# A change to a kernel

A Trainium2 kernel in Tile for eight cores. Each change is traced through the code before it is run; then its result is given, and at the end why.

## The inputs

From the reference program:

~~~python
D_MODEL = 1024
BATCH = 1
SEQ = 512
DEPTH = 1
N_HEADS = 8
HEAD_DIM = 64
ATTN_WIDTH = N_HEADS * HEAD_DIM
MOBA_BLOCK = 256
MOBA_TOPK = 3
Q_CHUNK = 128
POOL_WINDOWS = (2, 4, 8, 16)
N_POOL_GROUPS = len(POOL_WINDOWS)
POOL_WIDTH = D_MODEL // 2
POOL_GROUP_IN = POOL_WIDTH // N_POOL_GROUPS
POOL_GROUP_OUT = D_MODEL // N_POOL_GROUPS
N_BRANCHES = 2
IN_PROJ_WIDTH = 3 * ATTN_WIDTH + POOL_WIDTH + N_BRANCHES * D_MODEL
N_EXPERT_GROUPS = 4
EXPERTS_PER_GROUP = 8
N_EXPERTS = N_EXPERT_GROUPS * EXPERTS_PER_GROUP
TOP_K_INNER = 2
EXPERT_HIDDEN = 256
N_ADA = 6
EPS = 1e-6
kernel_name = "hybrid_moba_pool_hiermoe_adaln"
_drawn_inputs = setup_float32
def setup_float32(seed: int = 0) -> dict:
    key = jax.random.key(0)
    ks = jax.random.split(key, 24)
    f32 = jnp.float32
    L, D = DEPTH, D_MODEL
    def nrm(k, shape, s):
        return jax.random.normal(k, shape, f32) * s
    return {
        "x": nrm(ks[0], (BATCH, SEQ, D), 1.0),
        "c": nrm(ks[1], (BATCH, D), 1.0),
        "w_ada": nrm(ks[2], (L, D, N_ADA * D), 0.5 * D ** -0.5),
        "b_ada": nrm(ks[3], (L, N_ADA * D), 0.01),
        "norm1": 1.0 + nrm(ks[4], (L, D), 0.05),
        "w_in": nrm(ks[5], (L, D, IN_PROJ_WIDTH), D ** -0.5),
        "q_norm": 1.0 + nrm(ks[6], (L, HEAD_DIM), 0.05),
        "k_norm": 1.0 + nrm(ks[7], (L, HEAD_DIM), 0.05),
        "w_attn_up": nrm(ks[8], (L, ATTN_WIDTH, D), ATTN_WIDTH ** -0.5),
        "w_pool": nrm(ks[9], (L, N_POOL_GROUPS, POOL_GROUP_IN, POOL_GROUP_OUT), POOL_GROUP_IN ** -0.5),
        "pool_scale": 1.0 + nrm(ks[10], (L, D), 0.1),
        "w_out": nrm(ks[11], (L, D, D), D ** -0.5),
        "norm2": 1.0 + nrm(ks[12], (L, D), 0.05),
        "w_router_g": nrm(ks[13], (L, D, N_EXPERT_GROUPS), D ** -0.5),
        "b_router_g": nrm(ks[14], (L, N_EXPERT_GROUPS), 0.01),
        "w_router_e": nrm(ks[15], (L, D, N_EXPERTS), D ** -0.5),
        "b_router_e": nrm(ks[16], (L, N_EXPERTS), 0.01),
        "w1": nrm(ks[17], (L, N_EXPERT_GROUPS, EXPERTS_PER_GROUP, D, EXPERT_HIDDEN), D ** -0.5),
        "w3": nrm(ks[18], (L, N_EXPERT_GROUPS, EXPERTS_PER_GROUP, D, EXPERT_HIDDEN), D ** -0.5),
        "w2": nrm(ks[19], (L, N_EXPERT_GROUPS, EXPERTS_PER_GROUP, EXPERT_HIDDEN, D), EXPERT_HIDDEN ** -0.5),
    }
def setup_float32(seed=0):
    import zlib
    import numpy as np
    out = dict(_drawn_inputs(seed))
    spreads = {}
    factors = {'b_ada': 4.5,
     'norm1': 5.324,
     'q_norm': 8.0,
     'k_norm': 8.0,
     'pool_scale': 3.319,
     'norm2': 3.939,
     'b_router_g': 8.0,
     'b_router_e': 8.0}
    for name, (base, spread) in spreads.items():
        noise = np.random.default_rng([zlib.crc32(name.encode()), seed]).standard_normal(out[name].shape)
        drawn = base * np.exp(spread * noise) if base else spread * noise
        out[name] = __import__('jax').numpy.asarray(drawn.astype(out[name].dtype))
    for name, factor in factors.items():
        out[name] = (out[name] * factor).astype(out[name].dtype)
    return out
def setup_inputs():
    return {k: jnp.asarray(v).astype(jnp.bfloat16) for k, v in setup_float32(0).items()}
~~~

## The kernel

This version passes the check below. Parts that the changes do not touch are left out, as marked.

~~~python
import numpy as np
import ml_dtypes
from concourse import mybir
import concourse.bass as bass
F = mybir.dt.float32
BF = mybir.dt.bfloat16
FR = mybir.dt.float32r
H = mybir.dt.float16
ET = mybir.EngineType
U32 = mybir.dt.uint32
ALU = mybir.AluOpType
ACT = mybir.ActivationFunctionType
AX = mybir.AxisListType
ALL = [list(range(8))]
EIGHT = ("core_a", "core_b", "hbm")
EPS = 1e-6
NEG = -1e30
SLOTS = 64
def input_shard_spec():
    grp = ("core_a", "core_b")
    return {
        "w_ada": (None, EIGHT, None),
        "c": (None, EIGHT),
        "w_pool": (None, grp, None, "hbm"),
        "w1": (None, grp, "hbm", None, None),
        "w3": (None, grp, "hbm", None, None),
        "w2": (None, grp, "hbm", None, None),
    }
# ... lines 29 to 56 left out
def kernel(tc, ins, outs):
    nc = tc.nc
    cbn, cfn, tabn = _consts()
    cb_d = nc.inline_tensor(cbn, name="kc_cb")
    cf_d = nc.inline_tensor(cfn, name="kc_cf")
    tab_d = nc.inline_tensor(tabn, name="kc_tab")
    with tc.sbuf_pool(name="sb", bufs=1) as sb, tc.psum_pool(name="ps", bufs=8) as pp, \
            tc.sbuf_pool(name="mx", bufs=1) as mxp:
        _body(tc, ins, outs, sb, pp, mxp, cb_d, cf_d, tab_d)
def _body(tc, ins, outs, sb, pp, mxp, cb_d, cf_d, tab_d):
    nc = tc.nc
    V, S, G, T, SY = nc.vector, nc.scalar, nc.gpsimd, nc.tensor, nc.sync
    out = outs[0]
    HAND = {ET.PE, ET.Activation, ET.DVE, ET.SP, ET.Pool}
    def st(shape, dt, name, **kw):
        return sb.tile(shape, dt, name=name, **kw)
    def after(a, b):
        tc.add_manual_dep(a.ins, b.ins.name,
                          mybir.DependencyInfo(mybir.DependencyClass.Sync, mybir.DependencyReason.DATA), reason="pace")
    def bank(shape=(128, 512), dt=F, name="bank"):
        return pp.tile(list(shape), dt, name=name, tag="b")
    def bcast(dst, src, pattern, n=None):
        kw = {"repeat": pattern} if " S p" not in pattern.split("->")[0] and "S" not in pattern.split("->")[0] else {"rearrange": pattern}
        with tc.collective(replica_groups=ALL, shared_outs=[dst], sems=1) as cc:
            (recv,) = cc.sems
            inc = cc.remote_dma_broadcast_einops(dst, src, remote_sem=recv, **kw)
            cc.wait_inc(recv, inc, acquire=[dst])
    def warm(n, src, d=None):
        d = d or bank(name="warm")
        for i in range(n):
            T.matmul(d[:], src[:, 0:128], src[:, 0:512], start=True, stop=True)
    ROW = [128, 8, 64]
    kept = {}
    with tc.manual_schedule(engines=HAND):
        pools = _early(**locals())
    _dense(nc, tc, V, S, G, T, SY, st, mxp, bank, bcast, **kept)
    for p in pools:
        p.__exit__(None, None, None)
def _early(tc, ins, outs, sb, pp, mxp, cb_d, cf_d, tab_d, nc, V, S, G, T, SY, out, HAND, st, after, bank, bcast, ROW, warm, kept):
    ea = tc.sbuf_pool(name="ea", bufs=1)
    eap = ea.__enter__()
    e1 = tc.sbuf_pool(name="e1", bufs=1)
    e1p = e1.__enter__()
    def et(shape, dt, name, **kw):
        return eap.tile(shape, dt, name=name, **kw)
    S.preload_act_table_set("natural_log_exp_and_others")
    zero = e1p.tile([128, 512], BF, name="zero", offset=16384)
# ... lines 104 to 108 left out
    wada = e1p.tile([128, 2048], BF, name="wada", offset=0)
# ... lines 110 to 113 left out
    xt = e1p.tile([128, 4, 1024], BF, name="xt", offset=4096)
    for i in range(4):
        SY.dma_start(out=xt[:, i, :], in_=ins["x"][0, i * 128:(i + 1) * 128, :])
    eva = st([128, 8, 16], F, "eva")
    evb = st([128, 8, 32], F, "evb")
    ada_cc = tc.collective(replica_groups=ALL, shared_outs=[eva[:]], sems=1)
    cc = ada_cc.__enter__()
    G.dma_start(out=vecs[0:48, :], in_=ins["b_ada"][0, :].rearrange("(a b) -> a b", b=128))
    G.dma_start(out=vecs[48:56, :], in_=ins["norm1"][0, :].rearrange("(a b) -> a b", b=128))
# ... lines 123 to 134 left out
    V.memset(epsc[:], EPS)
    onesf = et([128, 128], F, "onesf")
    V.memset(onesf[:], 1.0)
    hb = e1p.tile([128, 128], F, name="hb", offset=24576)
    V.memset(hb[:], 0.0)
# ... lines 140 to 143 left out
    V.tensor_copy(onesH[:], hb[:])
    V.tensor_copy(ones1[:], onesf[:, 0:2])
    p32 = et([128, 528], F, "p32")
    sbt = et([128, 528], F, "sbt")
    V.memset(p32[:, 0:16], 0.0)
    th = st([128, 1], F, "th")
    S.activation(th[:], ccol[:], ACT.Exp, scale=-1.0)
    V.tensor_scalar(th[:], th[:], 1.0, None, op0=ALU.add)
    V.reciprocal(th[:], th[:])
    ca = st([128, 1], F, "ca")
    V.tensor_tensor(ca[:], th[:], ccol[:], op=ALU.mult)
    chl = st([128, 2], BF, "chl")
    V.tensor_copy(chl[:, 0:1], ca[:])
    V.tensor_tensor(chl[:, 1:2], ca[:], chl[:, 0:1], op=ALU.subtract)
    mod = st([128, 48], F, "mod")
    def ada_mm(wada, c0, c1, nm):
        n = c1 - c0
        ps = bank((128, n, 2), F, "adaps")
        for j in range(n):
            T.matmul(ps[:, j, :], wada[:, j * 128:(j + 1) * 128], chl[:], start=True, stop=True)
        return ps
    def ada_sum(ps, nm):
        part = st([128, ps.shape[1]], F, "part" + nm)
        return part, V.tensor_reduce(part[:], ps[:], axis=AX.X, op=ALU.add)
    def ada_recv(every, c0, c1):
        red = V.tensor_reduce(mod[:, c0:c1], every[:].rearrange("p r f -> p f r"), axis=AX.X, op=ALU.add)
        V.tensor_tensor(mod[:, c0:c1], mod[:, c0:c1], badaT[:, c0:c1], op=ALU.add)
        return red
    tpid = T.partition_id()
    wb = bank(name="warm")
    warm(8, zero, wb)
    adaa = ada_mm(wada, 0, 16, "a")
    parta, reda = ada_sum(adaa, "a")
    inc = cc.remote_dma_broadcast_einops(eva[:], parta[:], remote_sem=cc.sems[0], repeat="R p f -> S p R f")
    cc.wait_inc(cc.sems[0], inc, acquire=[eva[:]])
    ada_cc.__exit__(None, None, None)
    win = et([128, 8, 320], BF, "win")
    wi = ins["w_in"]
    def load_win(off, idx, n, o):
        return SY.dma_start(out=win[:, :, o:o + n], in_=wi[0, :, bass.ds(idx * n + off, n)].rearrange("(k p) n -> p k n", p=128))
    after(load_win(0, pid, 64, 0), reda)
    load_win(512, pid, 64, 64)
    load_win(1024, pid, 64, 128)
    load_win(1536, p2, 128, 192)
    wg = et([128, 8, 256], FR, "wg")
    gpre = et([128, 2, 512], F, "gpre")
    wgb = gpre[:].bitcast(BF)
    for q in range(2):
        SY.dma_start(out=wgb[:, q, :].rearrange("p (k n) -> p k n", k=8),
                     in_=wi[0, :, bass.ds(pid * 128 + 2048 + 1024 * q, 128)].rearrange("(k p) n -> p k n", p=128))
    tab = st([128, 24], F, "tab")
    SY.dma_start(out=tab[:], in_=tab_d[bass.ds(pid, 1), :].broadcast_to([128, 24]))
    wpl = st([128, 128], BF, "wpl")
    SY.dma_start(out=wpl[:], in_=ins["w_pool"][0, 0, :, :])
    psb = st([128, 1], BF, "psb")
    SY.dma_start(out=psb[:], in_=ins["pool_scale"][0, bass.ds(pid * 128, 128)].rearrange("(p o) -> p o", o=1))
    xo = e1p.tile([64, 1024], BF, name="xo", offset=24576)
    SY.dma_start(out=xo[:], in_=ins["x"][0, bass.ds(pid * 64, 64), :])
    wadb = e1p.tile([128, 4096], BF, name="wadb", offset=16384)
    for i in range(4):
        SY.dma_start(out=wadb[:, i * 1024:1024 + i * 1024], in_=ins["w_ada"][0, :, 2048 + i * 1024:3072 + i * 1024])
    wup = mxp.tile([128, 8, 1024], BF, name="wup", offset=0)
    upv = ins["w_attn_up"][0, :, :].rearrange("(h d) n -> d h n", d=64)
# ... lines 207 to 216 left out
    wout = mxp.tile([128, 8, 1024], BF, name="wout", offset=16384)
    wov = ins["w_out"][0, :, :].rearrange("(k p) n -> p k n", p=128)
    for i in range(8):
        for h in range(2):
            SY.dma_start(out=wout[:, i, 512 * h:512 * h + 512], in_=wov[:, i, 512 * h:512 * h + 512])
    cf = st([128, 322], F, "cf")
    SY.dma_start(out=cf[:], in_=cf_d[:, :])
    vps = [bank((128, 64), BF, "vps") for _ in range(2)]
    wb2 = bank(name="warm")
    xps = [bank((128, 2, 512), BF, "xp") for _ in range(4)]
    warm(3, wada, wb2)
    for i in range(4):
        for k in range(8):
            T.transpose(xps[k // 2][:, k % 2, i * 128:(i + 1) * 128], xt[:, i, k * 128:(k + 1) * 128], ident)
        if i == 1:
            T.transpose(vps[0][:, 0:56], vecs[:], ident[0:56, 0:56])
            warm(1, xt[:, 0, :], wb2)
        if i == 2:
            warm(2, xt[:, 0, :], wb2)
    warm(2, xt[:, 0, :], wb2)
    T.transpose(vps[1][:, 0:9], vecs2[:], ident[0:9, 0:9])
    warm(2, xt[:, 0, :], wb2)
    ssq = st([128, 4], F, "ssq")
    junk = e1p.tile([128, 1024], BF, name="junk", offset=12288)
    junk2 = e1p.tile([128, 1024], BF, name="junk2", offset=14336)
# ... lines 242 to 248 left out
    A1 = st([128, 8], F, "A1")
    V.scalar_tensor_tensor(A1[:], mod[:, 8:16], 1.0, n1T, op0=ALU.add, op1=ALU.mult)
    V.scalar_tensor_tensor(junk2[:], xt[:, 3, :], 1.0, xt[:, 3, :], op0=ALU.mult, op1=ALU.mult, accum_out=ssq[:, 3:4])
    V.tensor_copy(vt[:, 56:65], vps[1][:, 0:9])
# ... lines 253 to 256 left out
    hl = et([128, 8, 512], BF, "hl")
    B1 = st([128, 8, 2], BF, "B1")
    B1g = st([128, 8, 2], FR, "B1g")
    hr = {}
    def widen(eng, k):
        hr[k] = e1p.tile([128, 512], FR, name="hr%d" % k, offset=2048 * ORD.index(k))
        eng.tensor_tensor(hr[k][:], hh[:, k, :], hl[:, k, :], op=ALU.add)
    rc = st([128, 12], F, "rc")
    rc2 = st([128, 2, 12], BF, "rc2")
    lnr = st([128, 4], F, "lnr")
    qk = bank(name="qk")
    pz = bank(name="pz")
    zbp = None
    rcT = et([24, 128], BF, "rcT")
    rsb = et([128, 512], F, "rsb")
    rib = et([128, 512], F, "rib")
    zb = st([128, 4], F, "zb")
    def zcol(ps, o, k, parts):
        for h in parts:
            T.matmul(ps[:], win[:, k, o:o + 128], h[:, k, :], start=(k == 0 and h is hh), stop=(k == 7 and h is hl),
                     skip_group_check=True)
    def zshift(g, o, n):
        for k in range(8):
            T.matmul(zbp[0:n, g, :], win[:, k, o:o + n], B1[:, k, :], start=(k == 0), stop=(k == 7))
        V.tensor_reduce(zb[0:n, g:g + 1], zbp[0:n, g, :], axis=AX.X, op=ALU.add)
    def rows(dst, r0):
        for i in range(4):
            T.matmul(dst[:, i * 128:(i + 1) * 128], sel24[:, r0 + i:r0 + i + 1].to_broadcast([24, 128]), rcT[:], start=True, stop=True)
    vz = bank((128, 4, 64), F, "vz")
    ORD = (0, 2, 4, 6, 1, 3, 5, 7)
    def vcol(k):
        for h in (hh, hl):
            for i in range(4):
                T.matmul(vz[:, i, :], h[:, k, i * 128:(i + 1) * 128], win[:, k, 128:192], start=(k == 0 and i == 0 and h is hh),
                         stop=(k == 7 and h is hl), skip_group_check=True)
    def hi(ps, o, k):
        T.matmul(ps[:], win[:, k, o:o + 128], hh[:, k, :], start=(k == 0), stop=False, skip_group_check=True)
    def lo(ps, o, k):
        T.matmul(ps[:], win[:, k, o:o + 128], hl[:, k, :], start=False, stop=(k == 7), skip_group_check=True)
    for ki, k in enumerate(ORD):
        xk = xps[k // 2][:, k % 2, :]
        S.activation(hh[:, k, :], xk, ACT.Copy, scale=A1[:, k:k + 1])
        if ki in (2, 5):
            xf = e1p.tile([128, 512], F, name="xf%d" % ki, offset={2: 12288, 5: 14336}[ki])
            S.activation(xf[:], xk, ACT.Copy, scale=A1[:, k:k + 1])
            G.tensor_tensor(hl[:, k, :], xf[:], hh[:, k, :], op=ALU.subtract)
            if ki == 2:
                widen(G, ORD[0])
# ... lines 305 to 309 left out
        else:
            V.scalar_tensor_tensor(hl[:, k, :], xk, A1[:, k:k + 1], hh[:, k, :], op0=ALU.mult, op1=ALU.subtract)
        hi(qk, 0, k)
        if ki > 0:
# ... lines 314 to 318 left out
        if ki == 7:
            S.copy(rcT[:], rps[:])
            for q in range(2):
                S.copy(wg[:, :, q * 128:(q + 1) * 128], wgb[:, q, :].rearrange("p (k n) -> p k n", k=8))
        if ki == 3:
            S.activation(lnr[:], ssq[:], ACT.Ln, scale=1.0 / 1024, bias=epsc[:, 0:1])
            S.activation(rc[:, 0:4], lnr[:], ACT.Exp, scale=-0.5)
            S.activation(rc[:, 4:8], lnr[:], ACT.Exp, scale=0.5)
            V.tensor_copy(B1[:, :, 0:1], mod[:, 0:8].unsqueeze(2))
            V.tensor_tensor(B1[:, :, 1:2], mod[:, 0:8].unsqueeze(2), B1[:, :, 0:1], op=ALU.subtract)
            V.tensor_copy(B1g[:, :, 0:1], mod[:, 0:8].unsqueeze(2))
            V.tensor_tensor(B1g[:, :, 1:2], mod[:, 0:8].unsqueeze(2), B1g[:, :, 0:1], op=ALU.subtract)
            V.tensor_scalar(rc[:, 8:12], ssq[:], EPS / 1024, EPS * EPS, op0=ALU.mult, op1=ALU.add)
            V.tensor_copy(rc2[:, 0, :], rc[:])
            V.tensor_tensor(rc2[:, 1, :], rc[:], rc2[:, 0, :], op=ALU.subtract)
        if ki == 5:
            rps = bank((24, 128), BF, "rps")
            T.transpose(rps[:], rc2[:].rearrange("p a b -> p (a b)"), ident)
    zbp = bank((128, 4, 2), F, "zbp")
    for k in range(8):
        T.matmul(zbp[:, 0, :], win[:, k, 0:128], B1[:, k, :], start=(k == 0), stop=(k == 7))
    V.tensor_reduce(zb[:, 0:1], zbp[:, 0, :], axis=AX.X, op=ALU.add)
    rbp = bank(name="rbp")
    rows(rbp, 4)
    S.copy(rib[:], rbp[:])
    vcol(ORD[4])
    vcol(ORD[5])
# ... lines 346 to 354 left out
    C = [slice(0, 256), slice(256, 512)]
    msq = [bank((128, 256), F, "msq") for _ in range(2)]
    for a in range(2):
        V.scalar_tensor_tensor(qf[:, C[a]], rib[:, C[a]], zb[:, 0:1], qk[:, C[a]], op0=ALU.mult, op1=ALU.add)
        S.activation(qsq[:, C[a]], qf[:, C[a]], ACT.Square)
    widen(V, ORD[6])
    widen(V, ORD[7])
    def msqmm(a):
        for i in range(2):
            T.matmul(msq[a][:, i * 128:(i + 1) * 128], sel24[:, 8 + 2 * a + i:9 + 2 * a + i].to_broadcast([24, 128]), rcT[:],
                     start=(i == 0), stop=False, skip_group_check=True)
        T.matmul(msq[a][:], onesH[:], qsq[:, C[a]], start=False, stop=True, skip_group_check=True)
    def qnorm(a):
        c = C[a]
        S.activation(rq[:, c], msq[a][:], ACT.Ln)
        S.activation(rq[:, c], rq[:, c], ACT.Exp, scale=-0.5)
        V.scalar_tensor_tensor(qkn[:, c], qf[:, c], gain[:, 0:1], rq[:, c], op0=ALU.mult, op1=ALU.mult)
    def qhi(a):
        c = C[a]
        S.copy(K1[64:128, c], qkn[64:128, c])
        S.copy(Lq[0:64, c], qkn[0:64, c])
        return G.tensor_copy(K1[0:64, c], qkn[64:128, c])
    def qlo(a):
        c = C[a]
        V.tensor_tensor(K2[64:128, c], qkn[64:128, c], K1[64:128, c], op=ALU.subtract)
        V.tensor_tensor(Lq[64:128, c], qkn[0:64, c], Lq[0:64, c], op=ALU.subtract)
        V.tensor_copy(K2[0:64, c], K2[64:128, c])
    rbp2 = bank(name="rbp2")
    vcol(ORD[6])
    vcol(ORD[7])
    rows(rbp2, 0)
    S.copy(rsb[:], rbp2[:])
    msqmm(0)
    msqmm(1)
# ... lines 389 to 399 left out
    for i in range(4):
        S.activation(vx[:, i, :], vz[:, i, :], ACT.Copy, scale=rc[:, i:i + 1])
    S.preload_act_table_set("exp_and_others")
    for i in range(8):
# ... lines 404 to 406 left out
    P = et([128, 1280], F, "P")
# ... lines 408 to 411 left out
    POFF = [0, 128, 384, 768]
    pT = [et([128, 384], FR, "pT0"), et([128, 512], FR, "pT1"), et([128, 384], FR, "pT2")]
    PT = {(0, 0): (0, 0), (0, 1): (0, 128), (1, 1): (0, 256), (0, 2): (1, 0), (0, 3): (1, 128), (1, 2): (1, 256), (1, 3): (1, 384),
          (2, 2): (2, 0), (2, 3): (2, 128), (3, 3): (2, 256)}
    at = et([128, 512], BF, "at")
    sps = {}
    def score(i):
        n = 128 * (i + 1)
        ps = sps[i] = bank((128, n), F, "sp")
        T.matmul(ps[:], Lq[:, i * 128:n], K1[:, 0:n], start=True, stop=False)
        T.matmul(ps[:], Lq[:, i * 128:n], K2[:, 0:n], start=False, stop=False)
        T.matmul(ps[:, i * 128:n], ident, maskS, start=False, stop=True)
    def softmax(i):
        n = 128 * (i + 1)
        V.reduce_max(mneg[:, i:i + 1], sps[i][:], axis=AX.X, negate=True)
        S.activation(P[:, POFF[i]:POFF[i] + n], sps[i][:], ACT.Exp, bias=mneg[:, i:i + 1], accum_out=den[:, i:i + 1])
    def recip(i):
        V.reciprocal(rden[:, i:i + 1], den[:, i:i + 1])
        V.tensor_scalar(diag[:, i, :], ident, rden[:, i:i + 1], None, op0=ALU.mult)
    tps = {}
    def turn(i):
        for j in range(i + 1):
            g, c0 = PT[(j, i)]
            if g not in tps:
                tps[g] = bank((128, (384, 512, 384)[g]), F, "tp")
            T.matmul(tps[g][:, c0:c0 + 128], P[:, POFF[i] + 128 * j:POFF[i] + 128 * j + 128], diag[:, i, :], start=True, stop=True)
    avs = {}
    def weigh(a):
        av = avs[a] = bank((64, 256), F, "av")
        n = 2 * a + 2
        for j in range(n):
            lo = max(128 * j, 256 * a)
            g, c0 = PT[(j, lo // 128)]
            w = 256 * a + 256 - lo
            T.matmul(av[:, 256 - w:256], vx[:, j, :], pT[g][:, c0:c0 + w], start=(j == 0), stop=(j == n - 1))
    def attend(a):
        S.activation(at[0:64, C[a]], avs[a][:], ACT.Identity, bias=zb[0:64, 1:2])
        return V.scalar_tensor_tensor(at[64:128, C[a]], avs[a][:], zb[0:64, 1:2], at[0:64, C[a]], op0=ALU.add, op1=ALU.subtract)
    pl = et([128, 512], F, "pl")
    plh = et([128, 512], BF, "plh")
    pll = et([128, 512], BF, "pll")
    def pool_sum():
        V.tensor_tensor_scan(sbt[:, 16:528], p32[:, 16:528], p32[:, bass.ds(lag, 512)], 0.0, op0=ALU.add, op1=ALU.subtract)
    def pool_end():
        V.scalar_tensor_tensor(pl[:, 16:512], sbt[:, 32:528], tab[:, 4:5], p32[:, 32:528], op0=ALU.mult, op1=ALU.subtract)
        V.tensor_tensor(pl[:, 0:16], sbt[:, 16:32], tab[:, 8:24], op=ALU.mult)
        V.tensor_tensor(pl[:, 0:16], pl[:, 0:16], p32[:, 16:32], op=ALU.subtract)
    gsend = st([128, 2, 512], F, "gsend")
    gpz = bank(name="gpz")
    zbh = st([128, 2], F, "zbh")
    def gate_lin(q, ps):
        V.tensor_tensor(gpre[:, q, :], ps[:], rsb[:], op=ALU.mult)
    def gate_tanh(q, dst):
        S.activation(dst, gpre[:, q, :], ACT.Tanh, scale=0.5, bias=zbh[:, q:q + 1])
    gaz = bank(name="gaz")
    def gate(q, ps):
        for i, k in enumerate(ORD):
            T.matmul(ps[:], wg[:, k, q * 128:(q + 1) * 128], hr[k][:], start=(i == 0), stop=(i == 7))
    score(0)
    score(1)
    softmax(0)
    softmax(1)
    score(2)
    score(3)
    softmax(2)
    softmax(3)
    recip(0)
    recip(1)
    gate(0, gaz)
    gsh = bank((2, 256), F, "gsh")
    for k in range(8):
        T.matmul(gsh[:], B1g[:, k, :], wg[:, k, :], start=(k == 0), stop=(k == 7))
    adab = ada_mm(wadb, 16, 48, "b")
    gshs = e1p.tile([2, 256], F, name="gshs", offset=16384)
    S.copy(gshs[:], gsh[:])
    pool_sum()
    turn(0)
    turn(1)
    recip(2)
    recip(3)
    partb, _ = ada_sum(adab, "b")
    bcast(evb[:], partb[:], "R p f -> S p R f")
    arecv = st([128, 8, 64], BF, "arecv")
    grecv = [st([128, 8, 64], F, "grecv%d" % q) for q in range(2)]
    own_cc = tc.collective(replica_groups=ALL, shared_outs=[arecv[:], grecv[0][:], grecv[1][:]], sems=3)
    cc = own_cc.__enter__()
    pool_end()
    S.copy(pT[0][:], tps[0][:])
    S.copy(plh[:], pl[:])
    gate(1, gpz)
    for k in range(8):
        T.matmul(zbp[0:64, 1, :], win[:, k, 128:192], B1[:, k, :], start=(k == 0), stop=(k == 7))
    for q in range(2):
        T.matmul(zbp[:, 2 + q, 0:1], gshs[:, q * 128:(q + 1) * 128], onesf[0:2, 0:1], start=True, stop=True)
    turn(2)
    turn(3)
    gate_lin(0, gaz)
    V.tensor_tensor(pll[:], pl[:], plh[:], op=ALU.subtract)
    V.tensor_reduce(zb[0:64, 1:2], zbp[0:64, 1, :], axis=AX.X, op=ALU.add)
    V.tensor_scalar(zbh[:], zbp[:, 2:4, 0], 0.5, None, op0=ALU.mult)
    gate_tanh(0, gsend[:, 0, :])
    inc = cc.remote_dma_broadcast_einops(grecv[0][:], gsend[:, 0, :], remote_sem=cc.sems[0], rearrange="R p (S t) -> S p R t")
    gate_lin(1, gpz)
    ada_recv(evb, 16, 48)
    g1 = st([128, 8], F, "g1")
    V.tensor_scalar(g1[:], mod[:, 16:24], 0.5, None, op0=ALU.mult)
    A2 = st([128, 8], F, "A2")
    V.scalar_tensor_tensor(A2[:], mod[:, 32:40], 1.0, n2T, op0=ALU.add, op1=ALU.mult)
    B2s = st([128, 8, 2], BF, "B2s")
    V.tensor_copy(B2s[:, :, 0:1], mod[:, 24:32].unsqueeze(2))
    V.tensor_tensor(B2s[:, :, 1:2], mod[:, 24:32].unsqueeze(2), B2s[:, :, 0:1], op=ALU.subtract)
    m2 = st([128, 2, 2, 8], BF, "m2")
    V.tensor_copy(m2[:, :, 0, :], B2s[:].rearrange("p k q -> p q k"))
    V.tensor_copy(m2[:, 0, 1, :], mod[:, 40:48])
    V.tensor_tensor(m2[:, 1, 1, :], mod[:, 40:48], m2[:, 0, 1, :], op=ALU.subtract)
    weigh(0)
    S.copy(pT[1][:], tps[1][:])
    V.tensor_copy(pT[2][:], tps[2][:])
    bp = bank(name="bp")
    T.matmul(bp[:], wpl[:], plh[:], start=True, stop=False)
    T.matmul(bp[:], wpl[:], pll[:], start=False, stop=True)
    psc = st([128, 1], F, "psc")
    V.tensor_copy(psc[:], psb[:])
    gate_tanh(1, gpre[:, 1, :])
    weigh(1)
    m2p = bank((32, 128), BF, "m2p")
    T.transpose(m2p[:], m2[:].rearrange("p a b c -> p (a b c)"), ident)
    m2T = st([32, 128], BF, "m2T")
    attend(0)
    at_done = attend(1)
    V.tensor_copy(m2T[:], m2p[:])
    bpe = et([128, 512], F, "bpe")
    S.activation(bpe[:], bp[:], ACT.Copy, scale=psc[:, 0:1])
    V.scalar_tensor_tensor(gsend[:, 1, :], gpre[:, 1, :], 1.0, bpe[:], op0=ALU.add, op1=ALU.mult)
    inca = cc.remote_dma_broadcast_einops(arecv[:], at[:], remote_sem=cc.sems[1], rearrange="R p (S t) -> S p R t")
    incg = cc.remote_dma_broadcast_einops(grecv[1][:], gsend[:, 1, :], remote_sem=cc.sems[2], rearrange="R p (S t) -> S p R t")
    cc.wait_inc(cc.sems[0], inc, acquire=[grecv[0][:]])
    cc.wait_inc(cc.sems[1], inca, acquire=[arecv[:]])
    cc.wait_inc(cc.sems[2], incg, acquire=[grecv[1][:]])
    own_cc.__exit__(None, None, None)
    S.preload_act_table_set("natural_log_exp_and_others")
    xops = bank((128, 8, 64), BF, "xops")
    for k in range(8):
        T.transpose(xops[:, k, :], xo[:, k * 128:(k + 1) * 128], ident[0:64, 0:64])
    xoT = st(ROW, F, "xoT")
    S.copy(xoT[:], xops[:])
    brp = bank((128, 40), F, "brp")
    for k in range(8):
        for q in range(2):
            T.matmul(brp[:], B2s[:, k, q:q + 1].to_broadcast([128, 128]), wr[:, k, :], start=(k == 0 and q == 0), stop=False)
    T.matmul(brp[:], onesb[0:1, :], br[:], start=False, stop=True)
    brow = st([128, 40], F, "brow")
    V.tensor_copy(brow[:], brp[:])
    g2r = st([128, 2, 512], F, "g2r")
    warm(2, wout[:, 0, :])
    for hf in range(2):
        gps = bank(name="gps")
        for c in range(4):
            r = 8 + hf * 4 + c
            T.matmul(gps[:, c * 128:(c + 1) * 128], sel32[:, r:r + 1].to_broadcast([32, 128]), m2T[:], start=True, stop=True)
        S.copy(g2r[:, hf, :], gps[:])
    e1.__exit__(None, None, None)
    la = tc.sbuf_pool(name="la", bufs=1, reuse_waits="tile")
    lap = la.__enter__()
    def lt(shape, dt, name, **kw):
        return lap.tile(shape, dt, name=name, **kw)
    w13 = [(lt if e > 1 else st)([128, 2, 8, 256], BF, "w13_%d" % e) for e in range(4)]
    w2 = [(lt if e > 1 else st)([128, 2, 1024], BF, "w2_%d" % e) for e in range(4)]
    def load_expert(e, qs=(0, 1), first=None):
        for q in qs:
            nm = ("w1", "w3")[q]
            for h in range(4):
                ld = SY.dma_start(out=w13[e][:, q, 2 * h:2 * h + 2], in_=ins[nm][0, 0, e, 256 * h:256 * h + 256, :].rearrange("(k p) n -> p k n", p=128))
                if first is not None and h == 0:
                    after(ld, first)
    def load_w2(e, first=None):
        for h in range(4):
            ld = SY.dma_start(out=w2[e][:, h // 2, 512 * (h % 2):512 * (h % 2) + 512], in_=ins["w2"][0, 0, e, 128 * (h // 2):128 * (h // 2) + 128, 512 * (h % 2):512 * (h % 2) + 512])
            if first is not None and h == 0:
                after(ld, first)
    load_expert(0)
    load_w2(0)
    load_expert(1, (0,))
    load_expert(1, (1,), at_done)
    load_w2(1)
    for e in (2, 3):
        load_expert(e)
        load_w2(e)
    kept.update(_late(**locals()))
    return la, ea
def _late(mxp, nc, tc, V, S, G, T, SY, out, st, lt, after, bank, bcast, ROW, ident, onesb, ones1, cb, cf, wup, wout, wr, epsc,
          arecv, grecv, xoT, g1, A2, brow, g2r, B2s, mod, tpid, w13, w2, warm, load_expert, load_w2, **_):
    tri2 = cb[:, 384:512]
    islot = cb[:, 512:576]
    irow = cb[:, 576:608]
    tri128 = cb[:, 768:896]
    iota256 = cf[:, 0:256]
    iota32 = cf[:, 256:288]
    iota4 = cf[:, 256:260]
    rowid = cf[:, 320:322]
# ... lines 612 to 623 left out
    PAIR = [slice(2 * m, 2 * m + 2) for m in range(4)]
    for n in range(8):
        for r in range(8):
            T.matmul(bap[n // 2][:, n % 2, :], wup[:, r, n * 128:(n + 1) * 128], arecv[:, r, :], start=(r == 0), stop=(r == 7))
    def mlo(m):
        c = PAIR[m]
        G.tensor_tensor(ml[:, c], mg[:, c], mh[:, c], op=ALU.subtract)
    def gate2(eng, e, fc):
        w = w2[e][:, fc, :]
        eng.tensor_tensor(w, w, g2r[:].rearrange("p a b -> p (a b)"), op=ALU.mult)
    def gated(m):
        c = PAIR[m]
        V.scalar_tensor_tensor(mg[:, c], grecv[0][:, c], 1.0, bap[m][:], op0=ALU.add, op1=ALU.mult)
    def summed(m):
        c = PAIR[m]
        V.tensor_tensor(mg[:, c], mg[:, c], grecv[1][:, c], op=ALU.add)
        S.copy(mh[:, c], mg[:, c])
    gated(0)
    gated(1)
# ... lines 643 to 656 left out
    def proj(n, k):
        for w in (mh, ml):
            T.matmul(mo[n % 4][:, n // 4, :], wout[:, k, n * 128:(n + 1) * 128], w[:, k, :],
                     start=(n < 4 and k == 0 and w is mh), stop=(k == 7 and w is ml), skip_group_check=True)
    for m in range(2):
# ... lines 662 to 664 left out
    hc = [mxp.tile([128, 2, 256], BF, name="hc%d" % q, offset=1024 * q) for q in range(4)]
    hs = [mxp.tile([128, 2, 256], BF, name="hs%d" % q, offset=4096 + 1024 * q) for q in range(4)]
    ht = [st([128, 256], BF, "ht%d" % c) for c in range(2)]
    cw = st([128, 2, 32], H, "cw")
    ind = st([128, 2, 32], BF, "ind")
    tok_cc = tc.collective(replica_groups=ALL, shared_outs=[t[:] for t in hc + [cw, ind]], sems=6)
    cc = tok_cc.__enter__()
    htp = [bank((128, 256), BF, "htp") for _ in range(2)]
    lp = bank((128, 40), F, "lp")
    ms2 = bank((128, 2), F, "ms2")
    def turned(m):
        for dh in range(2):
            T.transpose(htp[m // 2][dh * 64:dh * 64 + 64, m % 2 * 128:m % 2 * 128 + 128], h2h[:, 4 * dh + m, :], ident)
    def token_rows(c):
        S.activation(ht[c][:], htp[c][:], ACT.Copy, scale=rs2[:, 0:1])
    def logits(m):
        for k in (m, m + 4):
            T.matmul(ms2[:], sq2[:, k].rearrange("p a b -> p (a b)"), onesb[:, 0:2], start=(k == 0), stop=(k == 7))
        for k in (m, m + 4):
            for hf in (0, 64):
                for w in (h2h, h2l):
                    T.matmul(lp[hf:hf + 64, :], w[:, k, :], wr[:, k, :], start=(k == 0 and w is h2h), stop=(k == 7 and w is h2l),
                             skip_group_check=True)
    for m in range(4):
# ... lines 689 to 692 left out
        for n in (m, m + 4):
            V.scalar_tensor_tensor(x2[:, n, :], mo[m][:, n // 4, :], g1[:, n:n + 1], xoT[:, n, :], op0=ALU.mult, op1=ALU.add)
        V.tensor_tensor(xa[:, c], x2[:, c], A2[:, c].unsqueeze(2).to_broadcast([128, 2, 64]), op=ALU.mult)
        S.copy(h2h[:, c], xa[:, c])
        xb = x2[:, c].unsqueeze(2).to_broadcast([128, 2, 2, 64])
        if m == 3:
# ... lines 699 to 701 left out
        if m == 3:
            warm(2, xwarm)
            turned(0)
            turned(1)
        G.tensor_tensor(h2l[:, c], xa[:, c], h2h[:, c], op=ALU.subtract)
    logits(0)
    logits(1)
# ... lines 709 to 711 left out
    logits(3)
    warm(6, xwarm)
    rs2 = st([128, 1], F, "rs2")
    S.activation(rs2[:], ms2[:, 0:1], ACT.Ln, scale=1.0 / 1024, bias=epsc[:, 0:1])
    S.activation(rs2[:], rs2[:], ACT.Exp, scale=-0.5)
    token_rows(0)
    token_rows(1)
# ... lines 719 to 722 left out
    V.tensor_copy(iotau[:], iota4)
    V.scalar_tensor_tensor(lg[:], lp[:], rs2[:, 0:1], brow[:], op0=ALU.mult, op1=ALU.add)
    gl = lg[:, 0:8]
    g8 = st([128, 8], F, "g8")
    V.max(out=g8[:], in_=gl)
    gi = st([128, 8], U32, "gi")
    V.max_index(out=gi[:], in_max=g8[:], in_values=gl)
# ... lines 730 to 733 left out
    V.scalar_tensor_tensor(el[:], pen[:].unsqueeze(2).to_broadcast([128, 4, 8]), NEG,
                           lg[:, 8:40].rearrange("p (a b) -> p a b", a=4), op0=ALU.mult, op1=ALU.add)
    V.tensor_scalar(gneg[:], g8[:, 0:1], -1.0, None, op0=ALU.mult)
    gex = st([128, 4], F, "gex")
# ... lines 738 to 741 left out
    V.max(out=e8[:], in_=elf)
    best = st([128, 8], F, "best")
    V.tensor_reduce(best[:], el[:].rearrange("p a (c e) -> p (a c) e", e=4), axis=AX.X, op=ALU.max)
    pick = st([128, 32], BF, "pick")
    tco = st([128, 8], BF, "tco")
# ... lines 747 to 749 left out
    T.matmul(rko[:], tri2[0:64, :], tco[0:64], start=True, stop=True)
    warm(1, xwarm)
    ex = st([128, 1], F, "ex")
    S.activation(ex[:], e8[:, 0:1], ACT.Exp, scale=-1.0, bias=e8[:, 1:2])
    S.preload_act_table_set("exp_and_others")
    ot = st([128, 2, 8, 16], BF, "ot")
    ei = st([128, 8], U32, "ei")
    V.max_index(out=ei[:], in_max=e8[:], in_values=elf)
# ... lines 758 to 765 left out
    cm2 = st([128, 32], F, "cm2")
    V.scalar_tensor_tensor(w12[:, 0:1], ex[:], 1.0, gsum[:], op0=ALU.add, op1=ALU.mult)
    V.reciprocal(w12[:, 0:1], w12[:, 0:1])
    V.tensor_scalar(cm2[:], iota32, eif[:, 1:2], None, op0=ALU.is_equal)
    hp = [bank((128, 2, 256), F, "hp") for _ in range(4)]
    def otm(a, rows):
        return ot[rows, a].rearrange("p r q -> p (r q)")
    def pack(c):
        for a in range(2):
            for dh in range(2):
                rows = slice(dh * 64, dh * 64 + 64)
                T.matmul(hp[2 * c + dh][:, a, :], otm(a, rows), ht[c][rows, :], start=(a == 0), stop=True, skip_group_check=True)
    def of_rows(src, dst):
        wp = bank((128, 2, 32), F, "wcp")
        for a in range(2):
            T.matmul(wp[:, a, :], otm(a, slice(0, 64)), src[0:64, :], start=(a == 0), stop=True, skip_group_check=True)
        return lambda: V.tensor_copy(dst[:], wp[:])
# ... lines 783 to 786 left out
    pack(1)
    warm(4, xwarm)
    fold()
    def row_send(q):
        (V.tensor_copy if q == 2 else S.copy)(hs[q][:], hp[q][:])
        return cc.remote_dma_broadcast_einops(hc[q][:].rearrange("p a f -> p (a f)"), hs[q][:].rearrange("p a f -> p (a f)"),
                                              remote_sem=cc.sems[q], rearrange="R (S p) f -> S (R p) f")
    def small(dst, src, sem):
        return cc.remote_dma_broadcast_einops(dst[:].rearrange("p a f -> p (a f)"), src[:].rearrange("p a f -> p (a f)"),
                                              remote_sem=cc.sems[sem], rearrange="R (S p) f -> S (R p) f")
    inci = small(ind, ic, 5)
    inch = [row_send(q) for q in range(4)]
    cc.wait_inc(cc.sems[5], inci, acquire=[ind[:]])
    for q in range(4):
        cc.wait_inc(cc.sems[q], inch[q], acquire=[hc[q][:]])
    gate2(G, 2, 1)
    posp = bank((128, 2, 4), F, "posp")
    mine = bass.ds(tpid * 4, 4)
    T.matmul(posp[:], tri128, ind[:, :, mine], start=True, stop=False)
    T.matmul(posp[:, 1, :], onesb[:], ind[:, 0, mine], start=False, stop=True)
    warm(2, xwarm)
    oh = mxp.tile([128, 2, 4, 64], BF, name="oh", offset=28672)
    xg = mxp.tile([128, 8, 256], BF, name="xg", offset=24576)
# ... lines 810 to 813 left out
    V.tensor_tensor(w12[:, 1:2], w12[:, 0:1], ex[:], op=ALU.mult)
    V.scalar_tensor_tensor(cmh[:], cm2[:], w12[:, 1:2], cm[:], op0=ALU.mult, op1=ALU.add)
    b2 = mod[:, 24:32]
    KS = [4 * (q % 2) + 2 * (q // 2) + i for q in range(4) for i in range(2)]
    for n, k in enumerate(KS):
# ... lines 819 to 822 left out
        if n % 2:
            V.tensor_scalar(xg[:, k, :], gb[:], b2[:, k:k + 1], None, op0=ALU.add)
        else:
            S.activation(xg[:, k, :], gb[:], ACT.Identity, bias=b2[:, k:k + 1])
        if n == 3:
            fold = of_rows(cmh, wc)
        if n == 5:
            fold()
            incc = small(cw, wc, 4)
            cc.wait_inc(cc.sems[4], incc, acquire=[cw[:]])
            tok_cc.__exit__(None, None, None)
            for e, fc in ((3, 0), (3, 1)):
# ... lines 835 to 839 left out
    counts = st([128, 12], F, "counts")
    V.scalar_tensor_tensor(counts[:, 0:4], ind[:, 1, bass.ds(vpid * 4, 4)], 256.0, posp[:, 1, :], op0=ALU.mult, op1=ALU.add)
    V.scalar_tensor_tensor(counts[:, 4:12], tco[:], 64.0, rko[:], op0=ALU.mult, op1=ALU.add)
    V.tensor_scalar(counts[:, 4:12], counts[:, 4:12], 2.0, None, op0=ALU.mult)
    most = st([128, 1], F, "most")
    V.reduce_max(most[:], counts[:], axis=AX.X)
    hid = lt([128, 4, 2, 64], BF, "hid")
    y = lt([128, 2, 2, 512], BF, "y")
    def down(pr):
        for hf in range(2):
# ... lines 850 to 855 left out
            if pr and hf:
                for c in range(2):
                    S.copy(y[:, pr, hf, c * 256:c * 256 + 256], yp[:, c * 256:c * 256 + 256])
            else:
                (S.copy if hf else V.tensor_copy)(y[:, pr, hf, :], yp[:])
    def up(e):
        ab = bank((128, 2, 2, 64), F, "ab")
        for k in KS:
            for m in range(2):
                for fc in range(2):
                    T.matmul(ab[:, m, fc, :], w13[e][:, m, k, fc * 128:(fc + 1) * 128], xg[:, k, e * 64:e * 64 + 64],
                             start=(k == KS[0] and m == 0 and fc == 0), stop=(k == KS[7]), skip_group_check=True)
        tt = st([128, 2, 64], F, "tt%d" % e)
        S.activation(tt[:], ab[:, 0], ACT.Tanh, scale=0.5)
        V.scalar_tensor_tensor(tt[:], tt[:], 1.0, ab[:, 0], op0=ALU.add, op1=ALU.mult)
        V.tensor_tensor(hid[:, e], tt[:], ab[:, 1], op=ALU.mult)
    up(0)
# ... lines 873 to 876 left out
    et = st([128, 2, 64], BF, "et")
    S.copy(et[:], etp[:])
    slp = bank((128, 2, 5), F, "slp")
    for pr in range(2):
# ... lines 881 to 890 left out
    for pr in range(2):
        V.tensor_scalar(sm[:, pr, :], iota256, sl[:, pr, 0:1], sl[:, pr, 1:2], op0=ALU.is_equal, op1=ALU.mult)
    S.copy(x2h[:], x2[:])
    G.tensor_tensor(x2l[:], x2[:], x2h[:], op=ALU.subtract)
    up(2)
    up(3)
    down(0)
    down(1)
    part = [mxp.tile([128, 2, 2, 128], BF, name="part%d" % c, offset=16384 + 1024 * c) for c in range(4)]
    precv = [mxp.tile([128, 2, 2, 128], BF, name="precv%d" % c, offset=8192 + 1024 * c) for c in range(4)]
    og = [mxp.tile([128, 8, 256], BF, name="og%d" % c, offset=24576 + 4096 * c) for c in range(2)]
    o = [st([128, 128], BF, "o%d" % c) for c in range(4)]
    mosts = st([128, 8, 1], F, "mosts")
    ov = out[0, :, :].rearrange("(r t) (h f) -> h t r f", r=8, h=2)
    with tc.collective(replica_groups=ALL, shared_outs=[t[:] for t in precv + og + [mosts]], sems=9) as cc:
        sems = cc.sems
        incm = cc.remote_dma_broadcast_einops(mosts[:], most[:], remote_sem=sems[8], repeat="R p f -> S p R f")
        ops = []
        for c in range(4):
# ... lines 910 to 912 left out
        def rows_out(c, pr):
            for a in range(2):
                T.matmul(ops[c][a][:, a], sm[:, pr, a * 128:(a + 1) * 128], y[:, pr, :, c * 128:(c + 1) * 128],
                         start=(pr == 0 and (a == 0 or c in (0, 3))), stop=(pr == 1), skip_group_check=True)
        rows_out(0, 0)
        rows_out(1, 0)
        for c in range(4):
            rows_out(c, 1)
            if c in (0, 3):
                S.copy(part[c][:, 0], ops[c][0][:, 0])
                V.tensor_copy(part[c][:, 1], ops[c][1][:, 1])
            else:
                (V.tensor_copy if c == 1 else S.copy)(part[c][:], ops[c][0][:])
            if c < 2:
                rows_out(c + 2, 0)
            inc = cc.remote_dma_broadcast_einops(precv[c][:].rearrange("p a h f -> p (a h f)"), part[c][:].rearrange("p a h f -> p (a h f)"),
                                                 remote_sem=sems[c], rearrange="R (S p) f -> S (R p) f")
        for c in range(4):
            for w in (x2h, x2l):
                for dh in range(2):
                    T.matmul(fin[c][dh * 64:dh * 64 + 64, :], w[:, dh * 4 + c, :], ident, start=(w is x2h), stop=False, skip_group_check=True)
        for c in range(4):
            cc.wait_inc(sems[c], inc, acquire=[precv[c][:]])
            for a in range(2):
                for dh in range(2):
                    T.matmul(fin[c][dh * 64:dh * 64 + 64, :], et[:, a, :], precv[c][:, a, dh, :], start=False, stop=(a == 1), skip_group_check=True)
            (S.copy if c % 2 else V.tensor_copy)(o[c][:], fin[c][:])
            inc2 = cc.remote_dma_broadcast_einops(og[c // 2][:, :, c % 2 * 128:c % 2 * 128 + 128], o[c][:], remote_sem=sems[4 + c], repeat="R p f -> S p R f")
        cc.wait_inc(sems[8], incm, acquire=[mosts[:]])
        for c in range(4):
            cc.wait_inc(sems[4 + c], inc2, acquire=[og[c // 2][:]])
    mostf = st([128, 1], F, "mostf")
    V.reduce_max(mostf[:], mosts[:].rearrange("p r o -> p (r o)"), axis=AX.X)
    mosti = st([128, 1], mybir.dt.int32, "mosti")
    V.tensor_copy(mosti[:], mostf[:])
    for c in range(2):
        SY.dma_start(out=ov[0][:, :, c * 256:(c + 1) * 256], in_=og[c][0:64])
        S.dma_start(out=ov[1][:, :, c * 256:(c + 1) * 256], in_=og[c][64:128])
    return {k: v for k, v in locals().items() if k in ("ht", "ident", "cmh", "x2h", "x2l", "ov", "mosti", "mod", "w13", "w2", "xa", "mg", "mh")}
def _dense(nc, tc, V, S, G, T, SY, st, mxp, bank, bcast, ident, ht, cmh, x2h, x2l, ov, mosti, mod, w13, w2, xa, mg, mh):
    most = nc.values_load(mosti[127:128, 0:1], min_val=0, max_val=512)
    with tc.If(most > SLOTS):
        hg = [mxp.tile([128, 8, 256], BF, name="hg%d" % c, offset=4096 * c) for c in range(2)]
        for c in range(2):
            bcast(hg[c][:], ht[c][:], "R p f -> S p R f")
        cgh = st([128, 8, 4], H, "cgh")
        cg = st([128, 8, 4], F, "cg")
        bcast(cgh[:], cmh[:], "R p (S e) -> S p R e")
        V.tensor_copy(cg[:], cgh[:])
        hT = mxp.tile([128, 8, 512], BF, name="hT", offset=8192)
# ... lines 963 to 969 left out
        hid = mxp.tile([128, 4, 2, 512], BF, name="dhid", offset=24576)
# ... lines 971 to 980 left out
        part = mxp.tile([128, 8, 512], BF, name="dpart", offset=16384)
# ... lines 982 to 996 left out
        precv = mxp.tile([128, 8, 512], BF, name="dprecv", offset=8192)
# ... lines 998 to 1008 left out
        og = mxp.tile([128, 8, 512], BF, name="dog", offset=24576)
# ... lines 1010 to 1013 left out
~~~

## The check

Each version is built for the chip and then run in the instruction-level simulator with its race detector on. The run must end, and the outputs must be finite and agree with the reference within bounds. A version can fail by a data race, a semaphore race, a deadlock, NaN or inf, wrong values, a read of memory that it has not written, or a refusal by the build. The simulator fills memory that was never written with NaN and refuses most reads of bytes that still belong to an earlier tile. Tile gives a tile its slot at its first write; tiles of one tag take their slots in the order in which the code first writes them, while other ready work may be reordered; a deadlock over slots is found when the kernel is built. The race detector takes semaphore waits and drains, with what follows from them, as order. Queue order serves between TensorE's matmuls and transposes, except in the row-tile case below; on another engine it does not order a compute instruction's write after an earlier compute instruction's read, whatever the distance. It also counts as data races, when nothing orders them, two engines on one PSUM bank and 32-partition quadrant, reads included; two matmuls from different row tiles of one tiling mode into one bank and quadrant; and two Pool instructions in which different Q7 cores both read or both write the same 16 partitions, the cores being counted from each operand's start partition. A wait on an engine's compute instruction covers its earlier compute instructions. Most reads of SBUF or PSUM bytes last written under another tensor's name are refused, padding included.

## Change 1, to the kernel above

~~~diff
--- before.py
+++ after.py
@@ -475,43 +475,61 @@
     score(3)
     softmax(2)
     softmax(3)
+    gate(0, gaz)
     recip(0)
     recip(1)
-    gate(0, gaz)
-    gsh = bank((2, 256), F, "gsh")
-    for k in range(8):
-        T.matmul(gsh[:], B1g[:, k, :], wg[:, k, :], start=(k == 0), stop=(k == 7))
-    adab = ada_mm(wadb, 16, 48, "b")
-    gshs = e1p.tile([2, 256], F, name="gshs", offset=16384)
-    S.copy(gshs[:], gsh[:])
-    pool_sum()
     turn(0)
     turn(1)
     recip(2)
     recip(3)
+    S.copy(pT[0][:], tps[0][:])
+    turn(2)
+    turn(3)
+    for k in range(8):
+        T.matmul(zbp[0:64, 1, :], win[:, k, 128:192], B1[:, k, :], start=(k == 0), stop=(k == 7))
+    pool_sum()
+    gsh = bank((2, 256), F, "gsh")
+    for k in range(8):
+        T.matmul(gsh[:], B1g[:, k, :], wg[:, k, :], start=(k == 0), stop=(k == 7))
+    S.copy(pT[1][:], tps[1][:])
+    V.tensor_copy(pT[2][:], tps[2][:])
+    V.tensor_reduce(zb[0:64, 1:2], zbp[0:64, 1, :], axis=AX.X, op=ALU.add)
+    weigh(0)
+    weigh(1)
+    gshs = e1p.tile([2, 256], F, name="gshs", offset=26624)
+    S.copy(gshs[:], gsh[:])
+    pool_end()
+    for q in range(2):
+        T.matmul(zbp[:, 2 + q, 0:1], gshs[:, q * 128:(q + 1) * 128], onesf[0:2, 0:1], start=True, stop=True)
+    adab = ada_mm(wadb, 16, 48, "b")
+    gate(1, gpz)
+    attend(0)
+    at_done = attend(1)
     partb, _ = ada_sum(adab, "b")
-    bcast(evb[:], partb[:], "R p f -> S p R f")
     arecv = st([128, 8, 64], BF, "arecv")
     grecv = [st([128, 8, 64], F, "grecv%d" % q) for q in range(2)]
-    own_cc = tc.collective(replica_groups=ALL, shared_outs=[arecv[:], grecv[0][:], grecv[1][:]], sems=3)
+    own_cc = tc.collective(replica_groups=ALL, shared_outs=[arecv[:], grecv[0][:], grecv[1][:], evb[:]], sems=4)
     cc = own_cc.__enter__()
-    pool_end()
-    S.copy(pT[0][:], tps[0][:])
+    inca = cc.remote_dma_broadcast_einops(arecv[:], at[:], remote_sem=cc.sems[1], rearrange="R p (S t) -> S p R t")
+    ince = cc.remote_dma_broadcast_einops(evb[:], partb[:], remote_sem=cc.sems[3], repeat="R p f -> S p R f")
+    cc.wait_inc(cc.sems[3], ince, acquire=[evb[:]])
     S.copy(plh[:], pl[:])
-    gate(1, gpz)
-    for k in range(8):
-        T.matmul(zbp[0:64, 1, :], win[:, k, 128:192], B1[:, k, :], start=(k == 0), stop=(k == 7))
-    for q in range(2):
-        T.matmul(zbp[:, 2 + q, 0:1], gshs[:, q * 128:(q + 1) * 128], onesf[0:2, 0:1], start=True, stop=True)
-    turn(2)
-    turn(3)
     gate_lin(0, gaz)
-    V.tensor_tensor(pll[:], pl[:], plh[:], op=ALU.subtract)
-    V.tensor_reduce(zb[0:64, 1:2], zbp[0:64, 1, :], axis=AX.X, op=ALU.add)
     V.tensor_scalar(zbh[:], zbp[:, 2:4, 0], 0.5, None, op0=ALU.mult)
     gate_tanh(0, gsend[:, 0, :])
     inc = cc.remote_dma_broadcast_einops(grecv[0][:], gsend[:, 0, :], remote_sem=cc.sems[0], rearrange="R p (S t) -> S p R t")
+    V.tensor_tensor(pll[:], pl[:], plh[:], op=ALU.subtract)
+    bp = bank(name="bp")
+    T.matmul(bp[:], wpl[:], plh[:], start=True, stop=False)
+    T.matmul(bp[:], wpl[:], pll[:], start=False, stop=True)
+    psc = st([128, 1], F, "psc")
+    V.tensor_copy(psc[:], psb[:])
     gate_lin(1, gpz)
+    bpe = et([128, 512], F, "bpe")
+    gate_tanh(1, gpre[:, 1, :])
+    S.activation(bpe[:], bp[:], ACT.Copy, scale=psc[:, 0:1])
+    V.scalar_tensor_tensor(gsend[:, 1, :], gpre[:, 1, :], 1.0, bpe[:], op0=ALU.add, op1=ALU.mult)
+    incg = cc.remote_dma_broadcast_einops(grecv[1][:], gsend[:, 1, :], remote_sem=cc.sems[2], rearrange="R p (S t) -> S p R t")
     ada_recv(evb, 16, 48)
     g1 = st([128, 8], F, "g1")
     V.tensor_scalar(g1[:], mod[:, 16:24], 0.5, None, op0=ALU.mult)
@@ -524,27 +542,10 @@
     V.tensor_copy(m2[:, :, 0, :], B2s[:].rearrange("p k q -> p q k"))
     V.tensor_copy(m2[:, 0, 1, :], mod[:, 40:48])
     V.tensor_tensor(m2[:, 1, 1, :], mod[:, 40:48], m2[:, 0, 1, :], op=ALU.subtract)
-    weigh(0)
-    S.copy(pT[1][:], tps[1][:])
-    V.tensor_copy(pT[2][:], tps[2][:])
-    bp = bank(name="bp")
-    T.matmul(bp[:], wpl[:], plh[:], start=True, stop=False)
-    T.matmul(bp[:], wpl[:], pll[:], start=False, stop=True)
-    psc = st([128, 1], F, "psc")
-    V.tensor_copy(psc[:], psb[:])
-    gate_tanh(1, gpre[:, 1, :])
-    weigh(1)
     m2p = bank((32, 128), BF, "m2p")
     T.transpose(m2p[:], m2[:].rearrange("p a b c -> p (a b c)"), ident)
     m2T = st([32, 128], BF, "m2T")
-    attend(0)
-    at_done = attend(1)
     V.tensor_copy(m2T[:], m2p[:])
-    bpe = et([128, 512], F, "bpe")
-    S.activation(bpe[:], bp[:], ACT.Copy, scale=psc[:, 0:1])
-    V.scalar_tensor_tensor(gsend[:, 1, :], gpre[:, 1, :], 1.0, bpe[:], op0=ALU.add, op1=ALU.mult)
-    inca = cc.remote_dma_broadcast_einops(arecv[:], at[:], remote_sem=cc.sems[1], rearrange="R p (S t) -> S p R t")
-    incg = cc.remote_dma_broadcast_einops(grecv[1][:], gsend[:, 1, :], remote_sem=cc.sems[2], rearrange="R p (S t) -> S p R t")
     cc.wait_inc(cc.sems[0], inc, acquire=[grecv[0][:]])
     cc.wait_inc(cc.sems[1], inca, acquire=[arecv[:]])
     cc.wait_inc(cc.sems[2], incg, acquire=[grecv[1][:]])
@@ -563,7 +564,6 @@
     brow = st([128, 40], F, "brow")
     V.tensor_copy(brow[:], brp[:])
     g2r = st([128, 2, 512], F, "g2r")
-    warm(2, wout[:, 0, :])
     for hf in range(2):
         gps = bank(name="gps")
         for c in range(4):
~~~

### Trace

1. Hunks in order.
   - Hunk 1 puts `gate(0, gaz)` before `recip(0)`/`recip(1)`. It moves `pool_sum`, the `gsh` matmuls, the `gshs` copy and `adab` behind the turns.
   - It moves `gshs` from offset 16384 to 26624 in `e1p`, and pulls both `weigh` and both `attend` calls forward.
   - The separate `bcast(evb[:], ...)` becomes part of `own_cc`: `sems=4`, with `evb` on `sems[3]`. The sends become `inca`, `ince`, `inc`, `incg`. `bp`, `psc`, `bpe` and `gate_tanh(1, ...)` move up.
   - Hunk 2 removes the old copies of those lines.
   - Hunk 3 removes `warm(2, wout[:, 0, :])`, which also removes one tile of tag "b".

2. Do the eight PSUM slots of tag "b" deadlock? First writes now run sp0..sp3, gaz, tp0, tp1, tp2, gsh, av0, av1, adaps, gpz, bp, m2p. `zbp` is held until `zbh`, and gaz until `gate_lin(0)`. Six slots remain.
   - sp0..sp3, tp0 and tp1 fill them.
   - tp2 can take sp0's slot, read by `softmax(0)`. gsh, av0 and av1 can take those of sp1..sp3.
   - adaps can follow tp0, read by `S.copy(pT[0][:], tps[0][:])`. gpz can follow tp1 and bp tp2, whose copies stand before `weigh(0)`. m2p can follow gsh, read by the `gshs` copy.
   Every such reader is written before the writer that needs its slot, so no circle forms.

3. Does any engine's order close a circle?
   - Vector: recips, `pool_sum`, pT[2] copy, `zb` reduce, `pool_end`, attends, `ada_sum`, `gate_lin(0)`.
   - Scalar: pT[0], pT[1], `gshs`, attend activations, `plh`, tanh.
   - TensorE: gate 0, turns, `zbp` column 1, gsh, weighs, `zbp` columns 2 and 3, adab, gate 1, bp.
   `turn(3)` needs `recip(3)`, which is earlier on Vector; pT[2] needs `turn(3)`; `weigh` needs pT; the `zbp` matmuls need `gshs`, whose copy needs only gsh; attends need the weighs. Each wait points backward in the text, so the orders are consistent.

4. Are the pT reads complete? g=0 holds (0,0), (0,1), (1,1), all written by the end of `turn(1)`, before the pT[0] copy. `weigh(0)` reads pT[0] columns 0:256 for j=0 and 256:384 for j=1. `weigh(1)` j=0 reads pT[1] 0:256, j=1 256:512, j=2 pT[2] 0:256, j=3 256:384. Both copies precede it. Closed.

5. Is `zbp` safe? `V.tensor_reduce(zb[0:64, 1:2], ...)` now stands before the matmuls into columns 2 and 3 of the same bank. Those matmuls use `start=True`, which by the Trainium skill's PSUM page clears written-bits over the bank but not data. No accumulation group is open there: k=7 of column 1 has run. The write after the Vector read is a same-bank access inside one tile, which Tile orders. `zb` is written before `attend` reads it as bias.

6. Does `gshs` at 26624 collide? It covers 26624 to 27648. `wadb` ends at 24576, and `xo` is 24576 plus 2048, ending exactly at 26624. `adab` reads `wadb` after `gshs` is written, so the old offset would have been wrong here; the new one is clear of it. Tiles in the left-out lines 104 to 113 might lie there, and are not guessed at. Space: the later `la` pool opens after `e1` closes and holds at least 2×8192 + 2×4096 + 1024 + 4096 = 29696 bytes, more than 27648, so this placement need not raise the peak.

7. Are the collective's semaphores distinct? `inc` uses 0, `inca` 1, `incg` 2, `ince` 3: one send and one wait each. `cc.wait_inc(cc.sems[3], ince, acquire=[evb[:]])` precedes `ada_recv(evb, 16, 48)`. Could waiting on `evb` before sends 0 and 2 hang? Each core sends `ince` before that wait, and `ince` needs `partb`, not a later send. `tok_cc` likewise waits on other semaphores before `incc`. All three remaining waits stand before `__exit__`.

8. Moved reads on Vector and Scalar: `pl` is written by `pool_end` before the `plh` copy, and `pll` follows it. `gate_lin(1)` writes `gpre[:, 1, :]` before its tanh, and `bpe` precedes the `gsend` product. `wgb` shares bytes with `gpre`, but was consumed into `wg` at `ki == 7`. Tanh, Copy and Identity all run before the next table preload.

9. `at_done` is defined before `load_expert(1, (1,), at_done)`. The removed `warm` only read `wout`; later `proj` matmuls read `wout` themselves and take their own wait.

10. No fault is found. The riskiest new access is the `evb` read inside the still-open `own_cc`, closed by its own `sems[3]` wait. What remains is an unseen `e1p` tile near 26624. The forecast is a pass.

Verdict before the run: it passes the check (chance of passing: 82 in 100).

### Result

The version passed the check.

## Why change 1 passed

A near version deadlocked:

~~~text
concourse.bass_interp.DeadlockException: Deadlock detected!
Tile gshs_668 (needed by I-669, InstTensorCopy from kernel.py::500) is waiting for a slot of tag 'offset=16384 bytes=1024 bufs=1 align_bytes=32' of pool 'e1' (bufs=1); live tiles on the bytes of that tag's free slots: wadb_215.
If tiles on the same bytes must be live at the same time, give one of them other bytes, for example with offset= or a larger ring window.
Core 0, ins I-673, InstMatmult from kernel.py::503 deadlocked waiting for instruction I-669, InstTensorCopy from kernel.py::500 to complete in instruction I-673
[cut]
~~~

From that version to this one:

~~~diff
--- before.py
+++ after.py
@@ -497,5 +497,5 @@
     weigh(0)
     weigh(1)
-    gshs = e1p.tile([2, 256], F, name="gshs", offset=16384)
+    gshs = e1p.tile([2, 256], F, name="gshs", offset=26624)
     S.copy(gshs[:], gsh[:])
     pool_end()
~~~

The easiest place to break is the placement of `gshs`. In the kernel before this change, `adab = ada_mm(wadb, 16, 48, "b")` stood before `gshs`, so the last read of `wadb` came first, and `gshs` could reuse offset 16384.

The change moves `adab` behind the matmuls that read `gshs`. `wadb` is 4096 BF elements, 8192 bytes from 16384 to 24576. With `gshs` at 16384, its copy needs `wadb` released. That release needs the `adab` matmuls, which follow on TensorE the `zbp[:, 2 + q, 0:1]` matmuls, and those need the copy. The near run's message shows this: `gshs_668` waits for a slot, the live tile is `wadb_215`, and matmul I-673 waits for copy I-669.

`offset=26624` breaks the circle. `gshs` takes 1024 bytes, 26624 to 27648, past `wadb` and past `xo`, which ends at 24576 + 2048 = 26624. The rule is Tile's: a tile gets its bytes at its first write, once tiles live on them are released. It comes from the stated check and the message, not from a skill page. The only differing line printed between the two versions is the offset.

On a chip. No chip run of this version is shown, and a pass in the simulator leaves that open.

The trace in hindsight. The forecast was right. Step 6 decided it: it gave `wadb` and `xo` their ends, saw that `adab` reads `wadb` after `gshs` is written, and found 26624 clear. It said only that the old offset "would have been wrong here" and did not name the slot deadlock. Recounted: the pT column ranges and the eight slots hold. Step 7 argued about a blocking wait, but `wait_inc` by default executes nothing; later accesses of `evb` wait, so its conclusion stands. Step 6 left open unseen tiles near 26624, lines left out; the run settles that doubt.

To carry over. When the last read of a tile is moved later, check every tile that reuses its bytes: if that tile's first write must come before the moved read, through engine order and data waits, give it bytes of its own.
